# A change to a kernel

A Trainium2 kernel in Tile for eight cores. Each change is traced through the code before it is run; then its result is given, and at the end why.

## The inputs

From the reference program:

~~~python
D_MODEL = 1024
BATCH = 1
SEQ = 1024
DEPTH = 1
DEC_BATCH = 1
DEC_SEQ = 1024
PAST_LEN = 128
GRID_W = 64
GLA_HEADS = 4
GLA_DK = 64
GLA_DV = 128
GLA_KEY = GLA_HEADS * GLA_DK
GLA_VAL = GLA_HEADS * GLA_DV
GLA_RANK = 16
GLA_TAU = 16.0
GLA_CHUNK = 64
POOL_GROUPS = 4
POOL_GC = 64
POOL_WIDTH = POOL_GROUPS * POOL_GC
POOL_WINDOWS = (2, 4, 8, 16)
NA_HEADS = 4
NA_HD = 64
NA_WIDTH = NA_HEADS * NA_HD
NA_WIN_R = 8
NA_WIN_C = 16
N_BRANCH = 3
D_FF = -(-8 * D_MODEL // (3 * 256)) * 256
DEEPNORM_ALPHA = (2 * DEPTH) ** 0.25
DEEPNORM_BETA = (8 * DEPTH) ** -0.25
LN_EPS = 1e-5
RMS_EPS = 1e-6
IN_SIZES = (GLA_KEY, GLA_KEY, GLA_VAL, GLA_VAL, 2 * GLA_RANK, POOL_WIDTH, 3 * NA_WIDTH, N_BRANCH * D_MODEL)
D_IN = sum(IN_SIZES)
IN_OFFSETS = [int(v) for v in np.cumsum(IN_SIZES)[:-1]]
kernel_name = 'hybrid_gla_pool_natten_encoder'
_first_inputs = setup_float32
_narrow_inputs = setup_float32
~~~

The reference program's inputs, by name, type and shape, before any split over the cores:

~~~text
x_prompt: bfloat16 [1, 1024, 1024]
x_sample: bfloat16 [1, 1024, 1024]
w_in: bfloat16 [1, 1024, 5664]
gla_up_f: bfloat16 [1, 16, 256]
gla_up_b: bfloat16 [1, 16, 256]
gla_bias_f: bfloat16 [1, 256]
gla_bias_b: bfloat16 [1, 256]
gla_norm: bfloat16 [1, 128]
pool_w: bfloat16 [1, 4, 64, 64]
pool_scale: bfloat16 [1, 256]
na_rpb: bfloat16 [1, 4, 15, 31]
w_br_a: bfloat16 [1, 512, 1024]
w_br_b: bfloat16 [1, 256, 1024]
w_br_c: bfloat16 [1, 256, 1024]
w_out: bfloat16 [1, 1024, 1024]
ln1_g: bfloat16 [1, 1024]
ln1_b: bfloat16 [1, 1024]
w_gate: bfloat16 [1, 1024, 2816]
w_up: bfloat16 [1, 1024, 2816]
w_down: bfloat16 [1, 2816, 1024]
ln2_g: bfloat16 [1, 1024]
ln2_b: bfloat16 [1, 1024]
~~~

## The kernel

This version passes the check below. Lines that stand in the diff are not repeated here, as marked.

~~~python
import numpy as np
import ml_dtypes
import concourse.bass as bass
import concourse.tile as tile
from concourse import mybir
BF = mybir.dt.bfloat16
F32 = mybir.dt.float32
U8 = mybir.dt.uint8
AF = mybir.ActivationFunctionType
OP = mybir.AluOpType
ALPHA = 2.0 ** 0.25
NEG = -1.0e30
KB = 1024
GROUPS = [list(range(8))]
def input_shard_spec():
    return {}
def _consts():
    ident = np.eye(128, dtype=np.float32)
    m = np.arange(128)[:, None]
    l = np.arange(128)[None, :]
    same = (m // 64) == (l // 64)
    maskf = (same & (m <= l)).astype(np.uint8)
    maskb = (same & (m >= l)).astype(np.uint8)
    band = np.zeros((4, 128, 5, 128), np.float32)
    for gi, w in enumerate((2, 4, 8, 16)):
        full = np.zeros((1024, 1024), np.float32)
        for t in range(1024):
            lo = max(t - w // 2, 0)
            hi = min(t + w - w // 2, 1024)
            full[lo:hi, t] = 1.0 / (hi - lo)
            full[t, t] -= 1.0
        band[gi, :, 0] = full[0:128, 0:128]
        band[gi, :, 1] = full[128:256, 128:256]
        band[gi, :, 2] = full[896:1024, 896:1024]
        band[gi, :, 3] = full[0:128, 128:256]
        band[gi, :, 4] = full[256:384, 128:256]
    colm = np.full((128, 3, 32), NEG, np.float32)
    rowm = np.full((128, 2, 12), NEG, np.float32)
    starts = (0, 8, 24, 32)
    for p in range(128):
        rq, cq = p // 16, p % 16
        for gt, g in enumerate((0, 1, 3)):
            c = 16 * g + cq
            c0 = min(max(c - 8, 0), 48)
            for ck in range(32):
                ca = starts[g] + ck
                if c0 <= ca < c0 + 16:
                    colm[p, gt, ck] = 0.0
        for half in range(2):
            r = rq + 8 * half
            r0 = min(max(r - 4, 0), 8)
            for rk in range(12):
                ra = rk + 4 * half
                if r0 <= ra < r0 + 8:
                    rowm[p, half, rk] = 0.0
    bf = lambda a: np.ascontiguousarray(a).astype(ml_dtypes.bfloat16)
    return bf(ident), maskf, maskb, bf(band.reshape(4, 128, 640)), bf(colm[::-1].reshape(128, 96)), bf(rowm[::-1].reshape(128, 24)), bf(ident[::-1])
def kernel(tc, ins, outs):
    nc = tc.nc
    pe, act, dve, pool_e, sp = nc.tensor, nc.scalar, nc.vector, nc.gpsimd, nc.sync
    pid = nc.partition_id()
    seq = pid // 4
    hd = pid % 4
    c_ident, c_mf, c_mb, c_band, c_col, c_row, c_flip = _consts()
    d_flip = nc.inline_tensor(c_flip, name="c_flip")
    d_ident = nc.inline_tensor(c_ident, name="c_ident")
    d_mf = nc.inline_tensor(c_mf, name="c_mf")
    d_mb = nc.inline_tensor(c_mb, name="c_mb")
    d_band = nc.inline_tensor(c_band, name="c_band")
    d_col = nc.inline_tensor(c_col, name="c_col")
    d_row = nc.inline_tensor(c_row, name="c_row")
    w_in = ins["w_in"]
    with tc.manual_schedule(engines={mybir.EngineType.SP}), tc.sbuf_pool(name="big", bufs=1) as sb, tc.psum_pool(name="ps", bufs=1) as ps, \
            tc.tile_pool(name="dr", bufs=1, space=bass.MemoryType.DRAM) as dr:
# ... lines 75 to 85 stand in the diff
            n = (n + 31) // 32 * 32
            t = T(name, shape, dt, cur[0])
            cur[0] += n
            return t
        ident = A("ident", [128, 128], BF)
        flip = A("flip", [128, 128], BF)
        ones = A("ones", [128, 128], BF)
        maskf = A("maskf", [128, 128], U8)
        maskb = A("maskb", [128, 128], U8)
        band = A("band", [128, 640], BF)
        upw = A("upw", [128, 128], BF)
        biasb = A("biasb", [128, 1], BF)
        gbias = A("gbias", [128, 1], F32)
        gnormb = A("gnormb", [128, 1], BF)
        gnorm = A("gnorm", [128, 1], F32)
        pscb = A("pscb", [128, 1], BF)
# ... lines 102 to 107 stand in the diff
        b1cb = A("b1cb", [128, 8], BF)
        small = A("small", [128, 128], F32)
        lnbc = A("lnbc", [128, 4, 1024], BF)
        assert cur[0] <= 14 * KB, cur[0]
        OFF_XO = 14 * KB
        OFF_WB = 22 * KB
        OFF_G = 54 * KB
        OFF_C = 102 * KB
        OFF_W = 117 * KB
        x_own = T("x_own", [128, 2, 1024], BF, OFF_XO)
        xoT = T("xoT", [128, 8, 256], BF, OFF_XO + 4 * KB)
        wbra = T("wbra", [128, 4, 1024], BF, OFF_WB)
        wbn = T("wbn", [128, 4, 1024], BF, OFF_WB + 8 * KB)
        wout = T("wout", [128, 8, 1024], BF, OFF_WB + 16 * KB)
        gw = [T(f"gw{j}", [128, 8, 512], BF, OFF_G + j * 8 * KB) for j in range(6)]
        tg = T("tg", [128, 24, 256], BF, OFF_C)
        xs = [T(f"xs{i}", [128, 1024], BF, OFF_W + i * 2 * KB) for i in range(8)]
# ... lines 125 to 131 stand in the diff
        with cmp.Else():
            for i in range(8):
                sp.dma_start(out=xs[i][:], in_=ins["x_sample"][0, i * 128:(i + 1) * 128, :])
        segs = [(320, None, 32), (256, 2336, 64), (0, 0, 64), (64, 256, 64),
                (384, 1824, 64), (448, 2080, 64), (512, 512, 128), (640, 1568, 64), (128, 1024, 128)]
        for (dst, base, n) in segs:
            if base is None:
                src = w_in[0, :, 1536:1568]
            else:
                src = w_in[0, :, bass.ds(hd * n + base, n)]
            sp.dma_start(out=wp[:, :, dst:dst + n], in_=src.rearrange("(k p) c -> p k c", p=128))
        dve.memset(upw[:], 0.0)
        act.dma_start(out=upw[64:80, 0:64], in_=ins["gla_up_f"][0, :, bass.ds(hd * 64, 64)])
        act.dma_start(out=upw[80:96, 64:128], in_=ins["gla_up_b"][0, :, bass.ds(hd * 64, 64)])
# ... lines 146 to 180 stand in the diff
        pool_e.tensor_copy(out=gnorm[:], in_=gnormb[:])
        pool_e.tensor_scalar(out=gnorm[:], in0=gnorm[:], scalar1=0.5, scalar2=None, op0=OP.mult)
        pool_e.tensor_copy(out=psc[0:64, :], in_=pscb[0:64, :])
        own = bass.ds(pid * 128, 128)
        sp.dma_start(out=x_own[:, 0, :], in_=ins["x_prompt"][0, own, :])
        sp.dma_start(out=x_own[:, 1, :], in_=ins["x_sample"][0, own, :])
        for j in range(6):
            sp.dma_start(out=gw[j][:], in_=w_in[0, :, 2592 + 512 * j:2592 + 512 * (j + 1)].rearrange("(k p) c -> p k c", p=128))
        sp.dma_start(out=wbra[:], in_=ins["w_br_a"][0].rearrange("(k p) c -> p k c", p=128))
        sp.dma_start(out=wbn[0:64], in_=ins["w_br_b"][0].rearrange("(k p) c -> p k c", p=64))
        sp.dma_start(out=wbn[64:128], in_=ins["w_br_c"][0].rearrange("(k p) c -> p k c", p=64))
        for j, nm in enumerate(("ln1_g", "ln1_b", "ln2_g", "ln2_b")):
            sp.dma_start(out=lnbc[:, j, :], in_=ins[nm][0, :].partition_broadcast(128))
        sp.dma_start(out=g1cb[:], in_=ins["ln1_g"][0, :].rearrange("(k p) -> p k", p=128), allow_slow_non_contiguous=True)
        sp.dma_start(out=b1cb[:], in_=ins["ln1_b"][0, :].rearrange("(k p) -> p k", p=128), allow_slow_non_contiguous=True)
        sp.dma_start(out=wout[:], in_=ins["w_out"][0].rearrange("(k p) c -> p k c", p=128))
        pool_e.tensor_copy(out=g1c[:], in_=g1cb[:])
        pool_e.tensor_copy(out=b1c[:], in_=b1cb[:])
        for i in range(8):
            pt = PMB(f"ptx{i}")
            for k in range(8):
                pe.transpose(pt[:, k * 128:(k + 1) * 128], xs[i][:, k * 128:(k + 1) * 128], ident[:])
            o = xT[:, :, i * 128:(i + 1) * 128]
            src = pt[:].rearrange("p (k t) -> p k t", k=8)
            if i % 2 == 0:
                dve.tensor_copy(out=o, in_=src)
            else:
                act.copy(out=o, in_=src)
        qq = T("qq", [128, 1024], BF, OFF_W)
# ... lines 210 to 294 stand in the diff
                    pe.matmul(pd[:, jj * 128:(jj + 1) * 128], lhsT=ket[64 * par:64 * par + 64, n // 2, :],
                              rhs=vt[64 * par:64 * par + 64, n // 2, :], start=True, stop=True)
                src = pd[:].rearrange("p (n e) -> p e n", n=4)
                n0 = 2 * q4 * 4 + par
                cnt = 4 if n0 + 6 < 15 else 3
                act.copy(out=d1[0:64, :, n0 + 1:n0 + 1 + 2 * cnt - 1:2], in_=src[0:64, :, 0:cnt])
                lo = 1 if n0 == 0 else 0
                hi_slot = 16 - (n0 + 2 * lo)
# ... lines 303 to 320 stand in the diff
            for jj in range(4):
                i = q4 * 4 + jj
                ts_ = slice(i * 128, (i + 1) * 128)
                pe.matmul(pf[:, jj * 128:(jj + 1) * 128], lhsT=kk[0:64, ts_], rhs=qq[0:64, ts_], start=True, stop=True)
                pe.matmul(pb[:, jj * 128:(jj + 1) * 128], lhsT=kk[64:128, ts_], rhs=qq[64:128, ts_], start=True, stop=True)
            dve.copy_predicated(out=af[:, q4 * 4:q4 * 4 + 4, :], mask=maskf[:].unsqueeze(1).to_broadcast([128, 4, 128]),
# ... lines 327 to 339 stand in the diff
                pe.matmul(p[:, sl], lhsT=vt[:, i, :], rhs=af[:, i, :], start=True, stop=False)
                pe.matmul(p[:, sl], lhsT=vt[:, i, :], rhs=ab[:, i, :], start=False, stop=False)
                for c in range(2):
                    n = 2 * i + c
# ... lines 344 to 360 stand in the diff
                i = q4 * 4 + jj
                srcs = [(i, 0 if i == 0 else 2 if i == 7 else 1)]
                if i > 0:
                    srcs.append((i - 1, 3))
                if i < 7:
                    srcs.append((i + 1, 4))
# ... lines 367 to 430 stand in the diff
                pe.transpose(pt[:, k * 128:(k + 1) * 128], x_own[:, b, k * 128:(k + 1) * 128], ident[:])
            dve.tensor_copy(out=xoT[:, :, b * 128:(b + 1) * 128], in_=pt[:].rearrange("p (k t) -> p k t", k=8))
        for cb2 in range(12):
            pg = PG(f"pg{cb2}")
            for u in range(2):
                cb = cb2 * 2 + u
                for k in range(8):
# ... lines 438 to 473 stand in the diff
        xh = [T(f"xh{b}", [128, 1024], BF, OFF_XO + 4 * KB + b * 2 * KB) for b in range(2)]
        mv = small
        def ln_stats(tin, base, eps):
            for n in range(2):
                dve.bn_stats(out=mv[:, base + n * 6:base + n * 6 + 6], in_=tin[:, n * 512:(n + 1) * 512])
            dve.bn_aggr(out=mv[:, base + 12:base + 14], in_=mv[:, base:base + 12])
# ... lines 480 to 500 stand in the diff
                if k % 2:
# ... lines 502 to 516 stand in the diff
            ld_wd(c)
        for b in range(2):
            pool_e.tensor_tensor(out=x1[b][:], in0=xh[b][:], in1=lnbc[:, 0, :], op=OP.mult)
            pool_e.tensor_tensor(out=x1[b][:], in0=x1[b][:], in1=lnbc[:, 1, :], op=OP.add)
        sil = [T(f"sil{z}", [128, 512], BF, OFF_XO + z * KB) for z in range(4)]
        yb = [T(f"yb{b}", [128, 1024], BF, OFF_XO + 4 * KB + b * 2 * KB) for b in range(2)]
        for b in range(2):
            for f4 in range(6):
                nb = 4 if f4 < 5 else 2
                pg, pu = PG(f"fg{b}{f4}"), PM(f"fu{b}{f4}")
                for u in range(nb):
                    f = f4 * 4 + u
                    fs = slice(f * 128, (f + 1) * 128)
                    for k in range(8):
                        pe.matmul(pg[:, u * 128:(u + 1) * 128], lhsT=wg[f4][:, k, u * 128:(u + 1) * 128], rhs=x1T[b][:, k, :], start=(k == 0), stop=(k == 7))
                    for k in range(8):
                        pe.matmul(pu[:, u * 128:(u + 1) * 128], lhsT=wu[f4][:, k, u * 128:(u + 1) * 128], rhs=x1T[b][:, k, :], start=(k == 0), stop=(k == 7))
                s_ = sil[f4 % 4]
                w = nb * 128
# ... lines 536 to 549 stand in the diff
                cc.wait_inc(es, inc, acquire=[every[b][:]])
            sp.dma_start(out=outs[b][0].rearrange("(r p) f -> p r f", r=8), in_=every[b][:], cond=(pid == 0))
~~~

## The check

Each version is built for the chip and then run in the instruction-level simulator with its race detector on. The run must end, and the outputs must be finite and agree with the reference within bounds. A version can fail by a data race, a semaphore race, a deadlock, NaN or inf, wrong values, a read of memory that it has not written, or a refusal by the build. The simulator fills memory that was never written with NaN and refuses most reads of bytes that still belong to an earlier tile. Tile gives a tile its slot at its first write; tiles of one tag take their slots in the order in which the code first writes them, while other ready work may be reordered; a deadlock over slots is found when the kernel is built.

## Change 1, to the kernel above

~~~diff
--- before.py
+++ after.py
@@ -75,11 +75,15 @@
         def T(name, shape, dt, off):
             return sb.tile(shape, dt, name=name, offset=off)
         def PM(name):
-            return ps.tile([128, 512], F32, name=name, tag="m", bufs=6)
+            return ps.tile([128, 512], F32, name=name, tag="m", bufs=3)
+        def PS(name):
+            return ps.tile([128, 512], F32, name=name, tag="s", bufs=3)
         def PG(name):
             return ps.tile([128, 512], F32, name=name, tag="g", bufs=2)
         def PMB(name):
-            return ps.tile([128, 1024], BF, name=name, tag="m", bufs=6)
+            return ps.tile([128, 1024], BF, name=name, tag="m", bufs=3)
+        def PSB(name):
+            return ps.tile([128, 1024], BF, name=name, tag="s", bufs=3)
         cur = [0]
         def A(name, shape, dt):
             n = int(np.prod(shape[1:])) * (4 if dt == F32 else 2 if dt == BF else 1)
@@ -102,6 +106,7 @@
         psc = A("psc", [128, 1], F32)
         poolw = A("poolw", [64, 64], BF)
         epsr = A("epsr", [128, 1], F32)
+        mhalf = A("mhalf", [128, 1], F32)
         g1c = A("g1c", [128, 8], F32)
         b1c = A("b1c", [128, 8], F32)
         g1cb = A("g1cb", [128, 8], BF)
@@ -125,7 +130,18 @@
         xT = T("xT", [128, 8, 1024], BF, OFF_W + 16 * KB)
         wp = T("wp", [128, 8, 704], BF, OFF_W + 32 * KB)
         M0 = OFF_W + 43 * KB
-        act.dma_start(out=ident[:], in_=d_ident[:, :])
+        M1 = M0 + 9 * KB
+        rst = T("rst", [128, 1024], BF, M1 + 12 * KB)
+        zt = dr.tile([23, 64], BF, name="zt")
+        ez = T("ez", [128, 2, 12, 48], BF, M0)
+        tb = T("tb", [128, 2, 3, 384], BF, M0 + 3 * KB)
+        colm = T("colm", [128, 3, 32], BF, M0 + 8 * KB)
+        rowm = T("rowm", [128, 2, 12], BF, M0 + 8 * KB + 256)
+        zero = T("zero", [32, 64], BF, M0 + 8 * KB + 512)
+        pool_e.memset(zero[:], 0.0)
+        pool_e.memset(mhalf[:], -0.5)
+        pool_e.dma_start(out=zt[:, :], in_=zero[0:23, :])
+        sp.dma_start(out=ident[:], in_=d_ident[:, :])
         with tc.If(pid < 4) as cmp:
             for i in range(8):
                 sp.dma_start(out=xs[i][:], in_=ins["x_prompt"][0, i * 128:(i + 1) * 128, :])
@@ -146,35 +162,30 @@
         col = lambda ap: ap.rearrange("a d -> d a")
         act.dma_start(out=biasb[0:64, :], in_=col(ins["gla_bias_f"][:, bass.ds(hd * 64, 64)]))
         act.dma_start(out=biasb[64:128, :], in_=col(ins["gla_bias_b"][:, bass.ds(hd * 64, 64)]))
-        pool_e.dma_start(out=maskf[:], in_=d_mf[:, :])
-        pool_e.dma_start(out=maskb[:], in_=d_mb[:, :])
-        zt = dr.tile([23, 64], BF, name="zt")
-        ez = T("ez", [128, 2, 12, 48], BF, M0)
-        tb = T("tb", [128, 2, 3, 384], BF, M0 + 3 * KB)
-        colm = T("colm", [128, 3, 32], BF, M0 + 8 * KB)
-        rowm = T("rowm", [128, 2, 12], BF, M0 + 8 * KB + 256)
-        zero = T("zero", [32, 64], BF, M0 + 8 * KB + 512)
-        pool_e.dma_start(out=flip[:], in_=d_flip[:, :])
-        pool_e.memset(zero[:], 0.0)
-        pool_e.dma_start(out=zt[:, :], in_=zero[0:23, :])
+        pool_e.memset(rst[:], 1.0)
+        pool_e.memset(rst[0:64].rearrange("p (n l) -> p n l", l=64)[:, :, 0:1], 0.0)
+        pool_e.memset(rst[64:128].rearrange("p (n l) -> p n l", l=64)[:, :, 63:64], 0.0)
         pool_e.dma_start(out=zt[4:19, 16:47], in_=ins["na_rpb"][0, bass.ds(hd, 1), :, :].rearrange("a r c -> (a r) c"))
-        pool_e.dma_start(out=colm[:], in_=d_col[:, :].rearrange("p (g c) -> p g c", g=3))
-        pool_e.dma_start(out=rowm[:], in_=d_row[:, :].rearrange("p (g c) -> p g c", g=2))
         zap = zt[:, :]
         for half in range(2):
             for a in range(8):
                 src = bass.AP(zap.tensor, zap.offset + (a + (4 if half == 0 else 0)) * 64, [[1, 16], [64, 12], [1, 48]])
-                (pool_e if half else act).dma_start(out=ez[a * 16:(a + 1) * 16, half], in_=src)
+                pool_e.dma_start(out=ez[a * 16:(a + 1) * 16, half], in_=src)
         for half in range(2):
             for gt, j0 in enumerate((16, 8, 0)):
                 o = tb[:, half, gt].rearrange("p (r c) -> p r c", c=32)
                 pool_e.tensor_tensor(out=o, in0=rowm[:, half].unsqueeze(2).to_broadcast([128, 12, 32]),
                                      in1=colm[:, gt].unsqueeze(1).to_broadcast([128, 12, 32]), op=OP.add)
                 pool_e.tensor_tensor(out=o, in0=ez[:, half, :, j0:j0 + 32], in1=o, op=OP.add)
-        pool_e.dma_start(out=band[:], in_=d_band[bass.ds(hd, 1)].rearrange("a p c -> (a p) c"))
-        pool_e.dma_start(out=poolw[:], in_=ins["pool_w"][0, bass.ds(hd, 1)].rearrange("a p c -> (a p) c"))
-        pool_e.dma_start(out=pscb[0:64, :], in_=col(ins["pool_scale"][:, bass.ds(hd * 64, 64)]))
-        pool_e.dma_start(out=gnormb[:], in_=col(ins["gla_norm"][:, :]))
+        sp.dma_start(out=colm[:], in_=d_col[:, :].rearrange("p (g c) -> p g c", g=3))
+        sp.dma_start(out=rowm[:], in_=d_row[:, :].rearrange("p (g c) -> p g c", g=2))
+        sp.dma_start(out=maskf[:], in_=d_mf[:, :])
+        sp.dma_start(out=maskb[:], in_=d_mb[:, :])
+        sp.dma_start(out=flip[:], in_=d_flip[:, :])
+        sp.dma_start(out=band[:], in_=d_band[bass.ds(hd, 1)].rearrange("a p c -> (a p) c"))
+        sp.dma_start(out=poolw[:], in_=ins["pool_w"][0, bass.ds(hd, 1)].rearrange("a p c -> (a p) c"))
+        sp.dma_start(out=pscb[0:64, :], in_=col(ins["pool_scale"][:, bass.ds(hd * 64, 64)]))
+        sp.dma_start(out=gnormb[:], in_=col(ins["gla_norm"][:, :]))
         dve.memset(ones[:], 1.0 / 128.0)
         dve.memset(epsr[:], 1e-6)
         dve.tensor_copy(out=gbias[:], in_=biasb[:])
@@ -210,85 +221,94 @@
         kk = T("kk", [128, 1024], BF, OFF_W + 2 * KB)
         lrT = T("lrT", [128, 1024], BF, OFF_W + 4 * KB)
         sgo = T("sgo", [128, 1024], BF, OFF_W + 6 * KB)
-        cqT = T("cqT", [64, 1024], BF, OFF_W + 8 * KB)
-        ckT = T("ckT", [64, 1024], BF, OFF_W + 10 * KB)
-        vt = T("vt", [128, 8, 128], BF, OFF_W + 12 * KB)
-        pin = T("pin", [128, 8, 64], BF, OFF_W + 14 * KB)
-        M1 = M0 + 9 * KB
+        cqk = T("cqk", [128, 2048], BF, OFF_W + 8 * KB)
+        vp = T("vp", [128, 8, 192], BF, OFF_W + 12 * KB)
+        cqT = cqk[0:64, 0:1024]
+        ckT = cqk[0:64, 1024:2048]
+        cvg = cqk[64:128, :].rearrange("p (g r c) -> p g r c", g=4, r=16)
+        vt = vp[:, :, 0:128]
+        pin = vp[:, :, 128:192]
+        starts = (0, 8, 24, 32)
         def proj(c0, m, n):
             pp = PM(f"pp{c0}_{n}")
             for k in range(8):
                 pe.matmul(pp[0:m, :], lhsT=wp[:, k, c0:c0 + m], rhs=xT[:, k, n * 512:(n + 1) * 512], start=(k == 0), stop=(k == 7))
             return pp
         hs = [slice(0, 512), slice(512, 1024)]
+        la = T("la", [128, 1024], F32, M1)
+        t1 = T("t1", [128, 1024], F32, M1 + 4 * KB)
+        bcum = T("bcum", [128, 1024], F32, M1 + 8 * KB)
         for n in range(2):
             pp = proj(256, 96, n)
             act.copy(out=lrT[0:96, hs[n]], in_=pp[0:96, :])
-        la = T("la", [128, 1024], F32, M1)
-        t1 = T("t1", [128, 1024], F32, M1 + 4 * KB)
-        bcum = T("bcum", [128, 1024], F32, M1 + 8 * KB)
-        rst = T("rst", [128, 1024], BF, M1 + 12 * KB)
-        pool_e.memset(rst[:], 1.0)
-        pool_e.memset(rst[0:64].rearrange("p (n l) -> p n l", l=64)[:, :, 0:1], 0.0)
-        pool_e.memset(rst[64:128].rearrange("p (n l) -> p n l", l=64)[:, :, 63:64], 0.0)
-        for n in range(2):
             pz = PM(f"pz{n}")
             pe.matmul(pz[:], lhsT=upw[64:96, :], rhs=lrT[64:96, hs[n]], start=True, stop=True)
             act.activation(out=t1[:, hs[n]], in_=pz[:], func=AF.Abs, bias=gbias[:])
             dve.tensor_scalar(out=la[:, hs[n]], in0=pz[:], scalar1=gbias[:], scalar2=0.0, op0=OP.add, op1=OP.min)
-        act.activation(out=t1[:], in_=t1[:], func=AF.Exp, scale=-1.0)
-        act.activation(out=t1[:], in_=t1[:], func=AF.Ln, bias=1.0)
-        dve.tensor_tensor(out=la[:], in0=la[:], in1=t1[:], op=OP.subtract)
-        dve.tensor_tensor_scan(out=bcum[0:64, :], data0=rst[0:64, :], data1=la[0:64, :], initial=0.0, op0=OP.mult, op1=OP.add)
-        dve.tensor_tensor_scan(out=bcum[64:128, ::-1], data0=rst[64:128, ::-1], data1=la[64:128, ::-1], initial=0.0, op0=OP.mult, op1=OP.add)
+            act.activation(out=t1[:, hs[n]], in_=t1[:, hs[n]], func=AF.Exp, scale=-1.0)
+            act.activation(out=t1[:, hs[n]], in_=t1[:, hs[n]], func=AF.Ln, bias=1.0)
+            dve.tensor_tensor(out=la[:, hs[n]], in0=la[:, hs[n]], in1=t1[:, hs[n]], op=OP.subtract)
+            dve.tensor_tensor_scan(out=bcum[0:64, hs[n]], data0=rst[0:64, hs[n]], data1=la[0:64, hs[n]], initial=0.0, op0=OP.mult, op1=OP.add)
+            rv_ = slice(n * 512 + 511, n * 512 - 1 if n else None, -1)
+            dve.tensor_tensor_scan(out=bcum[64:128, rv_], data0=rst[64:128, rv_], data1=la[64:128, rv_], initial=0.0, op0=OP.mult, op1=OP.add)
         for n in range(2):
             pp = proj(0, 128, n)
             act.activation(out=qq[0:64, hs[n]], in_=pp[0:64, :], func=AF.Copy, scale=0.125)
-            act.activation(out=qq[64:128, hs[n]], in_=pp[0:64, :], func=AF.Copy, scale=0.125)
             dve.tensor_copy(out=kk[0:64, hs[n]], in_=pp[64:128, :])
-            dve.tensor_copy(out=kk[64:128, hs[n]], in_=pp[64:128, :])
+            pool_e.tensor_copy(out=qq[64:128, hs[n]], in_=qq[0:64, hs[n]])
+            pool_e.tensor_copy(out=kk[64:128, hs[n]], in_=kk[0:64, hs[n]])
+        for n in range(2):
+            pp = proj(384, 128, n)
+            act.activation(out=cqT[:, hs[n]].rearrange("p (g r c) -> p g r c", g=4, r=8), in_=pp[0:64, :].rearrange("p (r g c) -> p g r c", r=8, g=4), func=AF.Copy, scale=0.125)
+            dve.tensor_copy(out=ckT[:, hs[n]], in_=pp[64:128, :])
         for i in range(8):
             pv = PM(f"pv{i}")
             for k in range(8):
                 pe.matmul(pv[:, 0:192], lhsT=xT[:, k, i * 128:(i + 1) * 128], rhs=wp[:, k, 512:704], start=(k == 0), stop=(k == 7))
-            act.copy(out=vt[:, i, :], in_=pv[:, 0:128])
-            dve.tensor_copy(out=pin[:, i, :], in_=pv[:, 128:192])
-        for n in range(2):
-            pp = proj(384, 128, n)
-            act.activation(out=cqT[:, hs[n]].rearrange("p (g r c) -> p g r c", g=4, r=8), in_=pp[0:64, :].rearrange("p (r g c) -> p g r c", r=8, g=4), func=AF.Copy, scale=0.125)
-            dve.tensor_copy(out=ckT[:, hs[n]], in_=pp[64:128, :])
+            act.copy(out=vp[:, i, :], in_=pv[:, 0:192])
         tgo = T("tgo", [128, 1024], BF, OFF_C + 12 * KB)
         for n in range(2):
             pp = proj(128, 128, n)
             act.activation(out=tgo[:, hs[n]], in_=pp[:], func=AF.Tanh, scale=0.5)
             dve.scalar_tensor_tensor(out=sgo[:, hs[n]], in0=tgo[:, hs[n]], scalar=1.0, in1=pp[:], op0=OP.add, op1=OP.mult)
-        pool_e.tensor_scalar(out=sgo[:], in0=sgo[:], scalar1=gnorm[:], scalar2=None, op0=OP.mult)
+        lr3 = lrT[0:64, :].rearrange("p (r c) -> p r c", c=64)
+        for g in range(4):
+            pool_e.tensor_copy(out=cvg[:, g], in_=lr3[:, :, starts[g]:starts[g] + 32])
         ep = T("ep", [128, 1024], BF, M1 + 4 * KB)
         em = T("em", [128, 1024], BF, M1 + 6 * KB)
         dec = T("dec", [128, 16], F32, M1 + 14 * KB)
-        act.activation(out=ep[:], in_=bcum[:], func=AF.Exp, scale=1.0 / 16)
-        act.activation(out=em[:], in_=bcum[:], func=AF.Exp, scale=-1.0 / 16)
+        kend = T("kend", [128, 1024], BF, M1 + 0 * KB)
+        ket = T("ket", [128, 8, 128], BF, M1 + 2 * KB)
+        d1 = T("d1", [128, 128, 16], F32, M1 + 15 * KB)
+        d0 = T("d0", [128, 16], F32, M1 + 14 * KB + 64)
         b3 = bcum[:].rearrange("p (n l) -> p n l", l=64)
         act.activation(out=dec[0:64], in_=b3[0:64, :, 63:64].rearrange("p n l -> p (n l)"), func=AF.Exp, scale=1.0 / 16)
         act.activation(out=dec[64:128], in_=b3[64:128, :, 0:1].rearrange("p n l -> p (n l)"), func=AF.Exp, scale=1.0 / 16)
-        kend = T("kend", [128, 1024], BF, M1 + 0 * KB)
-        dve.tensor_tensor(out=qq[:], in0=qq[:], in1=ep[:], op=OP.mult)
-        dve.tensor_tensor(out=kk[:], in0=kk[:], in1=em[:], op=OP.mult)
-        dve.tensor_tensor(out=kend[:].rearrange("p (n l) -> p n l", l=64), in0=kk[:].rearrange("p (n l) -> p n l", l=64),
-                          in1=dec[:].unsqueeze(2).to_broadcast([128, 16, 64]), op=OP.mult)
-        ket = T("ket", [128, 8, 128], BF, M1 + 2 * KB)
-        pk = PMB("pk")
-        for i in range(8):
-            pe.transpose(pk[:, i * 128:(i + 1) * 128], kend[:, i * 128:(i + 1) * 128], ident[:])
-        act.copy(out=ket[:].rearrange("p a b -> p (a b)"), in_=pk[:])
-        d1 = T("d1", [128, 128, 16], F32, M1 + 15 * KB)
-        d0 = T("d0", [128, 16], F32, M1 + 14 * KB + 64)
+        for n in range(2):
+            act.activation(out=em[:, hs[n]], in_=bcum[:, hs[n]], func=AF.Exp, scale=-1.0 / 16)
+            dve.tensor_tensor(out=kk[:, hs[n]], in0=kk[:, hs[n]], in1=em[:, hs[n]], op=OP.mult)
+            dve.tensor_tensor(out=kend[:, hs[n]].rearrange("p (n l) -> p n l", l=64), in0=kk[:, hs[n]].rearrange("p (n l) -> p n l", l=64),
+                              in1=dec[:, n * 8:n * 8 + 8].unsqueeze(2).to_broadcast([128, 8, 64]), op=OP.mult)
+            act.activation(out=ep[:, hs[n]], in_=bcum[:, hs[n]], func=AF.Exp, scale=1.0 / 16)
+            dve.tensor_tensor(out=qq[:, hs[n]], in0=qq[:, hs[n]], in1=ep[:, hs[n]], op=OP.mult)
         dve.memset(d1[:, :, 0:1], 0.0)
         dve.memset(d0[:, 0:1], 0.0)
         dve.tensor_copy(out=d0[0:64, 1:16], in_=dec[0:64, 0:15])
         dve.tensor_copy(out=d0[64:128, 1:16], in_=dec[64:128, 15:0:-1])
-        for par in range(2):
-            for q4 in range(2):
+        ssc = T("ssc", [128, 128, 16], BF, M1 + 23 * KB)
+        d0b = T("d0b", [128, 128, 16], F32, OFF_W + 16 * KB)
+        pool_e.tensor_copy(out=d0b[:], in_=d0[:].unsqueeze(1).to_broadcast([128, 128, 16]))
+        af = T("af", [128, 8, 128], BF, OFF_W + 32 * KB)
+        ab = T("ab", [128, 8, 128], BF, OFF_W + 34 * KB)
+        pool_e.memset(af[:], 0.0)
+        pool_e.memset(ab[:], 0.0)
+        pk = PMB("pk")
+        for i in range(8):
+            pe.transpose(pk[:, i * 128:(i + 1) * 128], kend[:, i * 128:(i + 1) * 128], ident[:])
+        for n in range(2):
+            act.copy(out=ket[:, n * 4:n * 4 + 4].rearrange("p a b -> p (a b)"), in_=pk[:, hs[n]])
+        for q4 in range(2):
+            for par in range(2):
                 pd = PM(f"pd{par}{q4}")
                 for jj in range(4):
                     n = 2 * (q4 * 4 + jj) + par
@@ -303,18 +323,11 @@
                 m = 4 - lo
                 stop = hi_slot - 2 * (m - 1) - 1
                 dve.tensor_copy(out=d1[64:128, :, hi_slot:(stop if stop >= 0 else None):-2], in_=src[64:128, :, lo:4])
-        ssc = T("ssc", [128, 128, 16], BF, M1 + 23 * KB)
-        d0b = T("d0b", [128, 128, 16], F32, OFF_W + 16 * KB)
-        pool_e.tensor_copy(out=d0b[:], in_=d0[:].unsqueeze(1).to_broadcast([128, 128, 16]))
         dve.tensor_tensor_scan(out=ssc[:].rearrange("p e n -> p (e n)"), data0=d0b[:].rearrange("p e n -> p (e n)"),
                                data1=d1[:].rearrange("p e n -> p (e n)"), initial=0.0, op0=OP.mult, op1=OP.add)
         sst = T("sst", [128, 16, 128], BF, OFF_W + 36 * KB)
         act.copy(out=sst[0:64], in_=ssc[0:64].rearrange("p e n -> p n e"))
         dve.tensor_copy(out=sst[64:128], in_=ssc[64:128, :, ::-1].rearrange("p e n -> p n e"))
-        af = T("af", [128, 8, 128], BF, OFF_W + 32 * KB)
-        ab = T("ab", [128, 8, 128], BF, OFF_W + 34 * KB)
-        pool_e.memset(af[:], 0.0)
-        pool_e.memset(ab[:], 0.0)
         for q4 in range(2):
             pf = PM(f"pf{q4}")
             pb = PM(f"pb{q4}")
@@ -327,13 +340,12 @@
                                 data=pf[:].rearrange("p (a b) -> p a b", a=4))
             dve.copy_predicated(out=ab[:, q4 * 4:q4 * 4 + 4, :], mask=maskb[:].unsqueeze(1).to_broadcast([128, 4, 128]),
                                 data=pb[:].rearrange("p (a b) -> p a b", a=4))
-        pack = T("pack", [128, 8, 2, 128], BF, OFF_W + 86 * KB)
+        packa = T("packa", [128, 8, 128], BF, OFF_W + 86 * KB)
+        packb = T("packb", [128, 8, 128], BF, OFF_W + 88 * KB)
         rs = T("rs", [128, 1024], F32, M1 + 15 * KB)
         osq = T("osq", [128, 1024], BF, M1 + 19 * KB)
-        po = []
         for q4 in range(2):
             p = PM(f"po{q4}")
-            po.append(p)
             for jj in range(4):
                 i = q4 * 4 + jj
                 sl = slice(jj * 128, (jj + 1) * 128)
@@ -344,17 +356,53 @@
                     pe.matmul(p[:, jj * 128 + c * 64:jj * 128 + (c + 1) * 64], lhsT=sst[:, n, :],
                               rhs=qq[:, n * 64:(n + 1) * 64], start=False, stop=(c == 1))
             act.activation(out=osq[:, hs[q4]], in_=p[:], func=AF.Square)
-        prs = []
-        for q4 in range(2):
             pr = PM(f"pr{q4}")
             pe.matmul(pr[:], lhsT=ones[:], rhs=osq[:, hs[q4]], start=True, stop=True)
-            act.activation(out=rs[:, hs[q4]], in_=pr[:], func=AF.Ln, bias=epsr[:])
-        act.activation(out=rs[:], in_=rs[:], func=AF.Exp, scale=-0.5)
-        dve.tensor_tensor(out=rs[:], in0=rs[:], in1=sgo[:], op=OP.mult)
-        for q4 in range(2):
-            dve.tensor_tensor(out=pack[:, q4 * 4:q4 * 4 + 4, 0, :], in0=po[q4][:].rearrange("p (a b) -> p a b", a=4),
+            act.activation(out=rs[:, hs[q4]], in_=pr[:], func=AF.Identity, bias=epsr[:])
+            pool_e.tensor_tensor(out=rs[:, hs[q4]], in0=rs[:, hs[q4]], in1=mhalf[:].to_broadcast([128, 512]), op=OP.pow)
+            dve.scalar_tensor_tensor(out=rs[:, hs[q4]], in0=rs[:, hs[q4]], scalar=gnorm[:], in1=sgo[:, hs[q4]], op0=OP.mult, op1=OP.mult)
+            dve.tensor_tensor(out=packa[:, q4 * 4:q4 * 4 + 4, :], in0=p[:].rearrange("p (a b) -> p a b", a=4),
                               in1=rs[:, hs[q4]].rearrange("p (a b) -> p a b", a=4), op=OP.mult)
-        pmT = T("pmT", [64, 1024], BF, M1 + 10 * KB)
+        vn = T("vn", [128, 16, 64], BF, M1 + 12 * KB)
+        pvn = PSB("pvn")
+        ck3 = ckT.rearrange("p (r c) -> p r c", c=64)
+        for g in range(4):
+            for rg in range(4):
+                pe.transpose(pvn[:, (g * 4 + rg) * 64:(g * 4 + rg + 1) * 64],
+                             cvg[:, g, rg * 4:rg * 4 + 4, :].rearrange("p a b -> p (a b)"), ident[64:128, 64:128])
+        act.copy(out=vn[:].rearrange("p a b -> p (a b)"), in_=pvn[:])
+        nmx = T("nmx", [128, 32], F32, M1 + 14 * KB + 128)
+        pr_ = [T(f"P{z}", [128, 384], BF, OFF_W + 28 * KB + z * 768) for z in range(2)]
+        pr_ += [T(f"P{z + 2}", [128, 384], BF, OFF_W + 40 * KB + z * 768) for z in range(2)]
+        prT = [T(f"PT{z}", [128, 3, 128], BF, OFF_W + 28 * KB + 1536 + z * 768) for z in range(2)]
+        prT += [T(f"PT{z + 2}", [128, 3, 128], BF, OFF_W + 40 * KB + 1536 + z * 768) for z in range(2)]
+        for half in range(2):
+            for g in range(4):
+                z = (half * 4 + g)
+                gt = (0, 1, 1, 2)[g]
+                S = PS(f"S{z}")
+                rk0 = 4 * half
+                pe.matmul(S[:, 0:384], lhsT=cqT[:, z * 128:(z + 1) * 128],
+                          rhs=ck3[:, rk0:rk0 + 12, starts[g]:starts[g] + 32], start=True, stop=False)
+                pe.matmul(S[:, 0:384], lhsT=flip[:], rhs=tb[:, half, gt, :], start=False, stop=True)
+                mx = nmx[:, z * 2:z * 2 + 1]
+                sm = nmx[:, z * 2 + 1:z * 2 + 2]
+                dve.tensor_reduce(out=mx, in_=S[:, 0:384], axis=mybir.AxisListType.X, op=OP.max, negate=True)
+                P = pr_[z % 4]
+                PT = prT[z % 4]
+                act.activation(out=P[:], in_=S[:, 0:384], func=AF.Exp, bias=mx, accum_out=sm)
+                dve.reciprocal(out=sm, in_=sm)
+                dve.tensor_scalar(out=P[:], in0=P[:], scalar1=sm, scalar2=None, op0=OP.mult)
+                ptp = S[:].bitcast(BF)
+                for c in range(3):
+                    pe.transpose(ptp[:, c * 128:(c + 1) * 128], P[:, c * 128:(c + 1) * 128], ident[:])
+                dve.tensor_copy(out=PT[:].rearrange("p a b -> p (a b)"), in_=ptp[:, 0:384])
+                for c in range(3):
+                    pe.matmul(S[64:128, 384:512], lhsT=vn[:, g * 4 + half + c, :], rhs=PT[:, c, :],
+                              start=(c == 0), stop=(c == 2))
+                o = packb[64:128, half * 4:half * 4 + 4, :].rearrange("p a (r c) -> p (a r) c", r=2)[:, :, g * 16:g * 16 + 16]
+                act.copy(out=o, in_=S[64:128, 384:512].rearrange("p (r c) -> p r c", r=8))
+        pmT = T("pmT", [64, 1024], BF, M0)
         for q4 in range(2):
             pq = PM(f"pq{q4}")
             for jj in range(4):
@@ -367,64 +415,18 @@
                 for z, (ii, bm) in enumerate(srcs):
                     pe.matmul(pq[0:64, jj * 128:(jj + 1) * 128], lhsT=pin[:, ii, :], rhs=band[:, bm * 128:(bm + 1) * 128],
                               start=(z == 0), stop=(z == len(srcs) - 1))
-            dve.tensor_copy(out=pmT[:, hs[q4]], in_=pq[0:64, :])
+            act.copy(out=pmT[:, hs[q4]], in_=pq[0:64, :])
             pw = PM(f"pw{q4}")
             pe.matmul(pw[0:64, :], lhsT=poolw[:], rhs=pmT[:, hs[q4]], start=True, stop=True)
-            dve.tensor_scalar(out=pack[0:64, q4 * 4:q4 * 4 + 4, 1, :], in0=pw[0:64, :].rearrange("p (a b) -> p a b", a=4),
-                              scalar1=psc[0:64, :], scalar2=None, op0=OP.mult)
-        vn = T("vn", [128, 16, 64], BF, M1 + 12 * KB)
-        pvn = PMB("pvn")
-        starts = (0, 8, 24, 32)
-        lr3 = lrT[0:64, :].rearrange("p (r c) -> p r c", c=64)
-        cvg = T("cvg", [64, 4, 16, 32], BF, OFF_W + 24 * KB)
-        for g in range(4):
-            pool_e.tensor_copy(out=cvg[:, g], in_=lr3[:, :, starts[g]:starts[g] + 32])
-        ck3 = ckT[:].rearrange("p (r c) -> p r c", c=64)
-        for g in range(4):
-            for rg in range(4):
-                pe.transpose(pvn[:, (g * 4 + rg) * 64:(g * 4 + rg + 1) * 64],
-                             cvg[:, g, rg * 4:rg * 4 + 4, :].rearrange("p a b -> p (a b)"), ident[0:64, 0:64])
-        act.copy(out=vn[:].rearrange("p a b -> p (a b)"), in_=pvn[:])
-        nmx = T("nmx", [128, 32], F32, M1 + 14 * KB + 128)
-        pr_ = [T(f"P{z}", [128, 384], BF, OFF_W + 28 * KB + z * 768) for z in range(2)]
-        pr_ += [T(f"P{z + 2}", [128, 384], BF, OFF_W + 40 * KB + z * 768) for z in range(2)]
-        prT = [T(f"PT{z}", [128, 3, 128], BF, OFF_W + 28 * KB + 1536 + z * 768) for z in range(2)]
-        prT += [T(f"PT{z + 2}", [128, 3, 128], BF, OFF_W + 40 * KB + 1536 + z * 768) for z in range(2)]
-        for half in range(2):
-            pn = ps.tile([128, 512], F32, name=f"pn{half}", tag="m", bufs=6)
-            for g in range(4):
-                z = (half * 4 + g)
-                gt = (0, 1, 1, 2)[g]
-                S = PM(f"S{z}")
-                rk0 = 4 * half
-                pe.matmul(S[:, 0:384], lhsT=cqT[:, z * 128:(z + 1) * 128],
-                          rhs=ck3[:, rk0:rk0 + 12, starts[g]:starts[g] + 32], start=True, stop=False)
-                pe.matmul(S[:, 0:384], lhsT=flip[:], rhs=tb[:, half, gt, :], start=False, stop=True)
-                mx = nmx[:, z * 2:z * 2 + 1]
-                sm = nmx[:, z * 2 + 1:z * 2 + 2]
-                dve.tensor_reduce(out=mx, in_=S[:, 0:384], axis=mybir.AxisListType.X, op=OP.max, negate=True)
-                P = pr_[z % 4]
-                PT = prT[z % 4]
-                act.activation(out=P[:], in_=S[:, 0:384], func=AF.Exp, bias=mx, accum_out=sm)
-                dve.reciprocal(out=sm, in_=sm)
-                dve.tensor_scalar(out=P[:], in0=P[:], scalar1=sm, scalar2=None, op0=OP.mult)
-                ptp = PMB(f"ptp{z}")
-                for c in range(3):
-                    pe.transpose(ptp[:, c * 128:(c + 1) * 128], P[:, c * 128:(c + 1) * 128], ident[:])
-                dve.tensor_copy(out=PT[:].rearrange("p a b -> p (a b)"), in_=ptp[:, 0:384])
-                for c in range(3):
-                    pe.matmul(pn[64:128, g * 128:(g + 1) * 128], lhsT=vn[:, g * 4 + half + c, :], rhs=PT[:, c, :],
-                              start=(c == 0), stop=(c == 2))
-            for b4 in range(4):
-                o = pack[64:128, half * 4 + b4, 1, :].rearrange("p (r g c) -> p g r c", r=2, g=4)
-                src = pn[64:128, :].rearrange("p (g r c) -> p g r c", g=4, r=8)[:, :, b4 * 2:b4 * 2 + 2, :]
-                dve.tensor_copy(out=o, in_=src)
-        recv = T("recv", [128, 8, 2, 128], BF, OFF_W + 82 * KB)
-        with tc.collective(replica_groups=GROUPS, shared_outs=[recv[:]], sems=1) as cc:
-            (rsem,) = cc.sems
-            inc = cc.remote_dma_broadcast_einops(recv[:].rearrange("p r a t -> p r (a t)"), pack[:].rearrange("p r a t -> p r (a t)"),
-                                                 remote_sem=rsem, rearrange="R P S F -> S P R F")
-            cc.wait_inc(rsem, inc, acquire=[recv[:]])
+            act.activation(out=packb[0:64, q4 * 4:q4 * 4 + 4, :], in_=pw[0:64, :].rearrange("p (a b) -> p a b", a=4),
+                           func=AF.Identity, scale=psc[0:64, :])
+        recva = T("recva", [128, 8, 128], BF, OFF_W + 82 * KB)
+        recvb = T("recvb", [128, 8, 128], BF, OFF_W + 84 * KB)
+        for (rc, pk_) in ((recva, packa), (recvb, packb)):
+            with tc.collective(replica_groups=GROUPS, shared_outs=[rc[:]], sems=1) as cc:
+                (rsem,) = cc.sems
+                inc = cc.remote_dma_broadcast_einops(rc[:], pk_[:], remote_sem=rsem, rearrange="R P S F -> S P R F")
+                cc.wait_inc(rsem, inc, acquire=[rc[:]])
         for b in range(2):
             pt = ps.tile([128, 1024], BF, name=f"pto{b}", tag="g", bufs=2)
             for k in range(8):
@@ -438,36 +440,52 @@
                     pe.matmul(pg[:, u * 256:(u + 1) * 256], lhsT=gw[cb // 4][:, k, (cb % 4) * 128:(cb % 4 + 1) * 128],
                               rhs=xoT[:, k, :], start=(k == 0), stop=(k == 7))
             act.activation(out=tg[:, cb2 * 2:cb2 * 2 + 2, :].rearrange("p a b -> p (a b)"), in_=pg[:], func=AF.Tanh, scale=0.5)
+        wd = []
+        for c in range(6):
+            wd.append(T(f"wd{c}", [128, 4 if c < 5 else 2, 1024], BF, OFF_G + c * 8 * KB))
+        def ld_wd(c):
+            n = 4 if c < 5 else 2
+            sp.dma_start(out=wd[c][:], in_=ins["w_down"][0, c * 512:c * 512 + n * 128, :].rearrange("(k p) c -> p k c", p=128))
+        def ld_gu(c):
+            n = 512 if c < 5 else 256
+            for (t_, nm) in ((wg[c], "w_gate"), (wu[c], "w_up")):
+                sp.dma_start(out=t_[:], in_=ins[nm][0, :, c * 512:c * 512 + n].rearrange("(k p) c -> p k c", p=128))
+        for c in range(3):
+            ld_wd(c)
+        fence = dr.tile([1, 64], BF, name="fence")
+        sp.dma_start(out=fence[0:1, 0:32], in_=recva[0:1, 0, 0:32])
+        sp.dma_start(out=fence[0:1, 32:64], in_=recvb[0:1, 0, 0:32])
         mT = T("mT", [128, 8, 256], BF, OFF_W + 78 * KB)
         um = [T(f"um{z}", [128, 512], BF, OFF_W + 74 * KB + z * KB) for z in range(4)]
-        rv = recv[:].rearrange("p (s h) a t -> p h a s t", s=2)
+        rva = recva[:].rearrange("p (s h) t -> p h s t", s=2)
+        rvb = recvb[:].rearrange("p (s h) t -> p h s t", s=2)
         for d2 in range(4):
-            pa, pb_, pc = PM(f"pa{d2}"), PM(f"pbb{d2}"), PM(f"pc{d2}")
+            PX = PS if d2 % 2 else PM
+            pa, pb_, pc = PX(f"pa{d2}"), PX(f"pbb{d2}"), PX(f"pc{d2}")
             for u in range(2):
                 d = d2 * 2 + u
                 dsl = slice(d * 128, (d + 1) * 128)
                 for h in range(4):
-                    pe.matmul(pa[:, u * 256:(u + 1) * 256], lhsT=wbra[:, h, dsl], rhs=rv[:, h, 0], start=(h == 0), stop=(h == 3))
+                    pe.matmul(pa[:, u * 256:(u + 1) * 256], lhsT=wbra[:, h, dsl], rhs=rva[:, h], start=(h == 0), stop=(h == 3))
                 for h in range(4):
-                    pe.matmul(pb_[:, u * 256:(u + 1) * 256], lhsT=wbn[0:64, h, dsl], rhs=rv[0:64, h, 1], start=(h == 0), stop=(h == 3))
-                    pe.matmul(pc[:, u * 256:(u + 1) * 256], lhsT=wbn[64:128, h, dsl], rhs=rv[64:128, h, 1], start=(h == 0), stop=(h == 3))
+                    pe.matmul(pb_[:, u * 256:(u + 1) * 256], lhsT=wbn[0:64, h, dsl], rhs=rvb[0:64, h], start=(h == 0), stop=(h == 3))
+                    pe.matmul(pc[:, u * 256:(u + 1) * 256], lhsT=wbn[64:128, h, dsl], rhs=rvb[64:128, h], start=(h == 0), stop=(h == 3))
             tgs = lambda br: tg[:, br * 8 + d2 * 2:br * 8 + d2 * 2 + 2, :].rearrange("p a b -> p (a b)")
             ua, ub = um[(d2 % 2) * 2], um[(d2 % 2) * 2 + 1]
             md = mT[:, d2 * 2:d2 * 2 + 2, :].rearrange("p a b -> p (a b)")
             dve.scalar_tensor_tensor(out=ua[:], in0=tgs(0), scalar=1.0, in1=pa[:], op0=OP.add, op1=OP.mult)
             dve.scalar_tensor_tensor(out=ub[:], in0=tgs(1), scalar=1.0, in1=pb_[:], op0=OP.add, op1=OP.mult)
             dve.scalar_tensor_tensor(out=md, in0=tgs(2), scalar=1.0, in1=pc[:], op0=OP.add, op1=OP.mult)
-            pool_e.tensor_tensor(out=ua[:], in0=ua[:], in1=ub[:], op=OP.add)
-            pool_e.tensor_tensor(out=md, in0=ua[:], in1=md, op=OP.add)
-        wg, wu, wd = [], [], []
+            ea = dve if d2 == 3 else pool_e
+            ea.tensor_tensor(out=ua[:], in0=ua[:], in1=ub[:], op=OP.add)
+            ea.tensor_tensor(out=md, in0=ua[:], in1=md, op=OP.add)
+        wg, wu = [], []
         off = OFF_W
         for c in range(6):
             n = 512 if c < 5 else 256
             wg.append(T(f"wg{c}", [128, 8, n], BF, off))
             wu.append(T(f"wu{c}", [128, 8, n], BF, off + n * 16))
             off += n * 32
-        for c in range(6):
-            wd.append(T(f"wd{c}", [128, 4 if c < 5 else 2, 1024], BF, OFF_G + c * 8 * KB))
         hT = [T(f"hT{b}", [128, 22, 128], BF, OFF_C + b * 5632) for b in range(2)]
         x1T = [T(f"x1T{b}", [128, 8, 128], BF, OFF_C + 11264 + b * 2048) for b in range(2)]
         every = [T("every0", [128, 8, 1024], BF, OFF_WB), T("every1", [128, 8, 1024], BF, OFF_W)]
@@ -480,21 +498,22 @@
             dve.tensor_scalar(out=mv[:, base + 14:base + 15], in0=mv[:, base + 13:base + 14], scalar1=eps, scalar2=None, op0=OP.add)
             pool_e.tensor_tensor(out=mv[:, base + 15:base + 16], in0=mv[:, base + 14:base + 15], in1=mhalf[:], op=OP.pow)
             return mv[:, base + 12:base + 13], mv[:, base + 15:base + 16]
-        mhalf = T("mhalf", [128, 1], F32, cur[0])
-        pool_e.memset(mhalf[:], -0.5)
-        OFF_L = OFF_XO
         tln = [T(f"tln{b}", [128, 1024], F32, OFF_WB + 24 * KB + b * 4 * KB) for b in range(2)]
         x1 = [T(f"x1_{b}", [128, 1024], F32, OFF_WB + 16 * KB + b * 4 * KB) for b in range(2)]
         tl0 = [T(f"tl0_{b}", [128, 1024], F32, OFF_W + 66 * KB + b * 4 * KB) for b in range(2)]
+        pws = {}
         for b in range(2):
             for n in range(2):
-                pw = PM(f"pwo{b}{n}")
+                pw = pws[b, n] = (PM if b else PS)(f"pwo{b}{n}")
                 for k in range(8):
                     pe.matmul(pw[:], lhsT=mT[:, k, b * 128:(b + 1) * 128], rhs=wout[:, k, n * 512:(n + 1) * 512], start=(k == 0), stop=(k == 7))
+        for b in range(2):
+            for n in range(2):
+                pw = pws[b, n]
                 dve.scalar_tensor_tensor(out=tl0[b][:, n * 512:(n + 1) * 512], in0=x_own[:, b, n * 512:(n + 1) * 512], scalar=2 * ALPHA, in1=pw[:], op0=OP.mult, op1=OP.add)
             mu, rstd = ln_stats(tl0[b], b * 16, 4e-5)
             dve.tensor_scalar(out=xh[b][:], in0=tl0[b][:], scalar1=mu, scalar2=rstd, op0=OP.subtract, op1=OP.mult)
-            px = PMB(f"px{b}")
+            px = PSB(f"px{b}")
             for k in range(8):
                 pe.transpose(px[:, k * 128:(k + 1) * 128], xh[b][:, k * 128:(k + 1) * 128], ident[:])
             for k in range(8):
@@ -502,15 +521,6 @@
                     act.activation(out=x1T[b][:, k, :], in_=px[:, k * 128:(k + 1) * 128], func=AF.Identity, scale=g1c[:, k:k + 1], bias=b1c[:, k:k + 1])
                 else:
                     dve.tensor_scalar(out=x1T[b][:, k, :], in0=px[:, k * 128:(k + 1) * 128], scalar1=g1c[:, k:k + 1], scalar2=b1c[:, k:k + 1], op0=OP.mult, op1=OP.add)
-        def ld_wd(c):
-            n = 4 if c < 5 else 2
-            sp.dma_start(out=wd[c][:], in_=ins["w_down"][0, c * 512:c * 512 + n * 128, :].rearrange("(k p) c -> p k c", p=128))
-        def ld_gu(c):
-            n = 512 if c < 5 else 256
-            for (t_, nm) in ((wg[c], "w_gate"), (wu[c], "w_up")):
-                sp.dma_start(out=t_[:], in_=ins[nm][0, :, c * 512:c * 512 + n].rearrange("(k p) c -> p k c", p=128))
-        for c in range(3):
-            ld_wd(c)
         for c in range(6):
             ld_gu(c)
         for c in range(3, 6):
@@ -536,14 +546,13 @@
                 act.activation(out=s_[:, 0:w], in_=pg[:, 0:w], func=AF.Silu)
                 dve.tensor_tensor(out=hT[b][:, f4 * 4:f4 * 4 + nb, :].rearrange("p a b -> p (a b)"), in0=s_[:, 0:w], in1=pu[:, 0:w], op=OP.mult)
             for n in range(2):
-                py = PM(f"py{b}{n}")
+                py = PS(f"py{b}{n}")
                 for f in range(22):
                     pe.matmul(py[:], lhsT=hT[b][:, f, :], rhs=wd[f // 4][:, f % 4, n * 512:(n + 1) * 512], start=(f == 0), stop=(f == 21))
                 dve.scalar_tensor_tensor(out=tln[b][:, n * 512:(n + 1) * 512], in0=x1[b][:, n * 512:(n + 1) * 512], scalar=ALPHA, in1=py[:], op0=OP.mult, op1=OP.add)
             mu, rstd = ln_stats(tln[b], 32 + b * 16, 1e-5)
-            dve.tensor_scalar(out=tln[b][:], in0=tln[b][:], scalar1=mu, scalar2=rstd, op0=OP.subtract, op1=OP.mult)
-            dve.tensor_tensor(out=tln[b][:], in0=tln[b][:], in1=lnbc[:, 2, :], op=OP.mult)
-            dve.tensor_tensor(out=yb[b][:], in0=tln[b][:], in1=lnbc[:, 3, :], op=OP.add)
+            dve.scalar_tensor_tensor(out=tln[b][:], in0=tln[b][:], scalar=mu, in1=lnbc[:, 2, :], op0=OP.subtract, op1=OP.mult)
+            dve.scalar_tensor_tensor(out=yb[b][:], in0=tln[b][:], scalar=rstd, in1=lnbc[:, 3, :], op0=OP.mult, op1=OP.add)
             with tc.collective(replica_groups=GROUPS, shared_outs=[every[b][:]], sems=1) as cc:
                 (es,) = cc.sems
                 inc = cc.remote_dma_broadcast_einops(every[b][:], yb[b][:], remote_sem=es, repeat="R p f -> S p R f")
~~~

### Trace

1. Hunks in order.
- PSUM tags: "m" 6 bufs becomes "m" 3 plus "s" 3; "g" stays at 2.
- `mhalf` becomes an `A` constant.
- `rst`, `zt`, `ez`, `tb`, `colm`, `rowm`, `zero` are declared earlier, with memsets; `ident` moves to the SP queue.
- Setup loads: `colm`, `rowm`, `maskf`, `maskb`, `flip` move to SP and to a later place, `band`, `poolw`, `pscb`, `gnormb` to SP only; all `ez` loads go to the Pool queue.
- GLA: `cqk` and `vp` replace `cqT`, `ckT`, `vt`, `pin`; the gate chain, scans and `ep`/`em` run per half.
- `d0b`, `af`, `ab` are written earlier; the `pd` loop is reordered.
- `pack` splits into `packa`/`packb`; rsqrt uses Pool `pow`; attention moves before pooling and reuses bank `S`.
- Two collectives replace one; `wd` loads move up; a DRAM `fence` is added.
- The branch sums, `wout` and FFN matmuls use the new tags; the final norm is fused.

2. PSUM: 3 + 3 + 2 = 8 banks of 2 KiB, which is all there are. Does any point hold four tiles of one tag? In the `po` loop, `p` and `pr` are live together, then the next pair: trip 0 takes two slots, trip 1 takes the third and then one that trip 0 has freed. `pf`, `pb` make two. In the `d2` loop, `PX = PS if d2 % 2 else PM` gives three tiles of one tag, freed by three DVE reads. `pws` holds two "s" for b=0 and two "m" for b=1; `px0` takes the third "s" or a freed one. No cycle appears.

3. SBUF constants, in bytes: ident, flip, ones 768; masks 256; band 1280; upw 256; twelve small entries plus the new `mhalf` at 32 each with poolw 128 come to at most 544; small 512; lnbc 8192. The sum is at most 11808, under the asserted 14336.

4. Setup loads: does each have its write before its first read? The removed lines were `pool_e.dma_start(out=colm[:], ...)` and the same for `rowm`, standing before the `tb` loops. The kept loops contain `pool_e.tensor_tensor(out=o, in0=rowm[:, half]..., in1=colm[:, gt]..., op=OP.add)`. The added `sp.dma_start(out=colm[:], ...)` and `sp.dma_start(out=rowm[:], ...)` stand after those loops.

By hand, half=0, gt=0: `rowm[:, 0]` and `colm[:, 0]` are read. Half=0, gt=1 reads `rowm[:, 0]`, `colm[:, 1]`. The last trip, half=1, gt=2, reads `rowm[:, 1]`, `colm[:, 2]`. At none of the six has any printed instruction written either tile.

5. Can another writer cover those bytes? `colm` is at M0 + 8 KB, 192 bytes; `rowm` at M0 + 8 KB + 256, 48 bytes; `zero` begins at +512. `ez` ends at 2304 bytes past M0; `tb` spans 3 KB to 7.5 KB. `wp` occupies 8·704·2 = 11264 bytes from OFF_W + 32 KB, ending at M0 exactly. `rst` is at M1 + 12 KB. So nothing else writes there before the adds.

6. Could the scheduler place the SP loads before the reads? SP is under `manual_schedule`, on its own queue, and could physically run early. But dependencies come from the access history in the order the code writes them. The reads are recorded first, so the later DMA is a write after read and is held until the Pool adds finish; no edge makes an add wait for the load. Even were that edge absent, nothing would make the adds wait. The read therefore meets never-written bytes, which the simulator fills with NaN. The `zt`, `ez` chain before it is ordered properly and does not supply those bytes.

7. The other moved loads: `maskf`/`maskb` are first read by `copy_predicated`, `flip` in attention, `band` and `poolw` in pooling, `pscb` and `gnormb` by the Pool copies below. All of those come after their loads. `ident` is loaded before the `ptx` transposes. `mhalf` is set by Pool before the `pow` that uses it. Only `colm` and `rowm` are misplaced.

8. Scans per half: n=0 gives `rv_` = slice(511, None, -1), n=1 gives slice(1023, 511, -1); both have 512 columns. `rst` is 0 at each chunk's first column going forward and at its last column in reverse, so `initial=0.0` at column 512 cuts nothing. `dec` reads all of `bcum` after both halves.

9. Merged tiles: `cqk[64:128]` as (g 4, r 16, c 32) has 4·16·32 = 2048 columns, matching. `cvg` sits on partitions 64 to 127 and is transposed with `ident[64:128, 64:128]`, the same rows. `vp` columns 0:128 and 128:192 match the `wp` order (512:640 from 1024-column base 512, then 640:704 pool).

10. Bank `S`: scores in columns 0:384 are read by DVE and ScalarE before the transposes overwrite them, since `P` depends on the Exp. The `pn` matmuls go to columns 384:512, partitions 64 to 127. Their start flag clears bits, not data, as the Trainium skill's page "PSUM — Partial Sum Buffer" states, so `ptp` data would survive. This closes.

11. Later parts: `ld_gu` reads `wg`, `wu` only when called, after their lists are filled. The two collectives have one semaphore each. The fused final norm computes (t − mu)·g, then ·rstd + b, which is the same algebra. `packb` is filled by attention on partitions 64:128 and by pooling on 0:64, both before the send.

12. Weighing: the read of `colm` and `rowm` before their only write occurs on every schedule and is met in setup, before attention. If the read itself were let through, NaN would enter `tb`, then the scores; that follows from the same fault and comes later. The forecast is a failure by a read of never-written memory.

Verdict before the run: it reads memory that it has not written, or goes out of bounds (chance of passing: 4 in 100).

### Result

The version read memory that it had not written, or went out of bounds.

~~~text
concourse.bass_interp.WorkerFailure: Worker process crashed during simulation: 1 (exit code 1), 2 (exit code 1), 3 (exit code 1), 4 (exit code 1), 6 (exit code 1), 8 (exit code 1)
Worker 1 raised RuntimeError: Attempt to read data for sbuf tensor rowm_160 (id: 54) accessed memory that's uninitialized
(The other workers' errors are in this exception's `raised`, and on stderr.)
~~~

## Trying a fix

Steps 4 to 6 found this fault. The message's `rowm_160` (id 54) is the tile `rowm`, the `in0` of the first add. Worker 1's error alone is printed. `colm`, the same add's `in1`, has the same fault, so both SP loads must precede the `tb` loops.

~~~diff
--- before.py
+++ after.py
@@ -167,4 +167,6 @@
         pool_e.memset(rst[64:128].rearrange("p (n l) -> p n l", l=64)[:, :, 63:64], 0.0)
         pool_e.dma_start(out=zt[4:19, 16:47], in_=ins["na_rpb"][0, bass.ds(hd, 1), :, :].rearrange("a r c -> (a r) c"))
+        sp.dma_start(out=colm[:], in_=d_col[:, :].rearrange("p (g c) -> p g c", g=3))
+        sp.dma_start(out=rowm[:], in_=d_row[:, :].rearrange("p (g c) -> p g c", g=2))
         zap = zt[:, :]
         for half in range(2):
@@ -178,6 +180,4 @@
                                      in1=colm[:, gt].unsqueeze(1).to_broadcast([128, 12, 32]), op=OP.add)
                 pool_e.tensor_tensor(out=o, in0=ez[:, half, :, j0:j0 + 32], in1=o, op=OP.add)
-        sp.dma_start(out=colm[:], in_=d_col[:, :].rearrange("p (g c) -> p g c", g=3))
-        sp.dma_start(out=rowm[:], in_=d_row[:, :].rearrange("p (g c) -> p g c", g=2))
         sp.dma_start(out=maskf[:], in_=d_mf[:, :])
         sp.dma_start(out=maskb[:], in_=d_mb[:, :])
~~~

Both loads are now recorded before the six pairs of adds, so each add waits for the bytes it reads. They stay on the SP queue and wait for nothing that the adds produce, so no cycle arises; no tile, byte or bank is added. The remaining risk is a second fault hidden behind this early stop, in the split collectives, the reuse of `S` or the retagged PSUM tiles; recounting these found none. Chance of passing: 87 in 100.

The patched version passed the check.

The run confirms that the patch, not run on a chip, cures the fault: both loads precede their readers, and no further failure shows. The two loads stay on the SP queue; only their later place in the code is given up. The adds now depend on loads issued behind those of `xs` and `wp`. Directly after the declarations of `colm` and `rowm` would be another place. The hunk for `colm` was not tested alone.

## Why change 1 failed

The rule that decides the case is that Tile takes dependencies from the accesses in code order, so a load written after a read is held behind that read and never supplies it; the check then refuses a read of bytes that nothing has written. Before the change, the Pool-queue loads of both tiles stood ahead of the loops.

A chip would be harmed too: the adds would use whatever SBUF held as the attention mask in `tb`, giving wrong scores. This follows from the code; not run.

The trace in hindsight. The forecast before the run of change 1 was right. Step 4 decided it, by setting the reads in the loops against the late loads; step 6 excluded a rescue by scheduling. The patched version passed, so the early stop hid no second fault that the check reports.

Step 3 miscounts in "twelve small entries plus the new `mhalf`": the 32-byte entries are eleven plus `mhalf`, twelve in all. They take 384 bytes, 512 with `poolw`, so the sum is 11776; the step's bound of at most 11808, under 14336, still holds.

Step 8 is false in "`dec` reads all of `bcum`": it reads one column of each 64-column chunk, the last on partitions 0 to 63 and the first on 64 to 127. Step 9 gives the source of the first 128 columns of `vp` as "from 1024-column base 512", which matches nothing printed: the entry `(512, 512, 128)` of `segs` takes 128 columns of `w_in` from `hd * 128 + 512`. The match of `vp` with `wp` that the step concludes still holds. None of these slips touches the verdict.

To carry over. When loads are moved to another place in a Tile kernel, whether or not their queue changes, find the first read of each loaded tile and check that its load still stands earlier in the code; a later load is ordered after the read, never before it.
